# Destination of the ScalarE absolute-value pass in a hand-synchronised L1-distance kernel

A Trainium2 kernel in Tile, reviewed for correctness before it was run.

## The reference

~~~python
import numpy as np
def setup_inputs():
    batch, dim = 1024, 4096
    return {
        "x": np.random.randn(batch, dim).astype(np.float32),
        "y": np.random.randn(batch, dim).astype(np.float32),
        "axis": -1,
    }
def reference(x: np.ndarray, y: np.ndarray, axis: int) -> np.ndarray:
    return np.sum(np.abs(x - y), axis=axis).astype(np.float32)
import numpy as _np_drawn
_drawn = setup_inputs
def setup_inputs():
    _np_drawn.random.seed(254050287)
    return _drawn()
~~~

## The kernel before

This version passed the check below.

~~~python
from contextlib import ExitStack
import concourse.bass as bass
import concourse.tile as tile
from concourse import mybir
from concourse._compat import with_exitstack
F32 = mybir.dt.float32
ABS = mybir.ActivationFunctionType.Abs
AX = mybir.AxisListType.X
F32 = mybir.dt.float32
ABS = mybir.ActivationFunctionType.Abs
AX = mybir.AxisListType.X
PIECES = [1728, 1024, 640, 384, 320]
HALVES = [2048, 2048]
class Entry:
    def __init__(self, nc):
        self.nc = nc
    def put(self, emit, before="UnconditionalBranch"):
        nc = self.nc
        hook = nc.inst_callbacks[-1]
        lower = nc._always_lower_symbolic_ap
        nc.remove_inst_callback(hook)
        nc._always_lower_symbolic_ap = False
        here = nc.cur_bb.bb.instructions
        n = len(here)
        try:
            emit()
        finally:
            nc._always_lower_symbolic_ap = lower
            nc.push_inst_callback(hook)
        here = nc.cur_bb.bb.instructions
        main = nc.main_func.blocks[0].instructions
        while len(here) > n:
            mine = here.pop(n)
            first = next(i for i, x in enumerate(main) if x.engine == mine.engine and x.opcode == before)
            main.insert(first, mine)
    def at_end(self, emit):
        nc = self.nc
        hook = nc.inst_callbacks[-1]
        here = nc.cur_bb.bb.name
        done = []
        def closing(ins):
            if done or nc.cur_bb.bb.name == here or ins.engine != mybir.EngineType.Pool:
                return
            mine = [x.opcode for x in nc.cur_bb.bb.instructions if x.engine == mybir.EngineType.SP]
            if mine.count("EventSemaphore") < 2:
                return
            done.append(ins)
            emit()
        nc.remove_inst_callback(hook)
        nc.push_inst_callback(closing)
        nc.push_inst_callback(hook)
@with_exitstack
def kernel_body(ctx, tc, x, y, axis, out):
    nc = tc.nc
    P = nc.NUM_PARTITIONS
    R, C = x.shape
    K = R // P
    xr = x.rearrange("(p k) c -> p k c", p=P, k=K)
    yr = y.rearrange("(p k) c -> p k c", p=P, k=K)
    orr = out.rearrange("(p k) -> p k", p=P, k=K)
    assert sum(PIECES) == C and sum(HALVES) == C
    n_part = len(PIECES) - 1
    n2 = len(HALVES)
    H = K // 2
    entry = Entry(nc)
    put = entry.put
    def sbuf(name, shape):
        return nc.alloc_sbuf_tensor(name, shape, F32, align_bytes=256).ap()
    xa = sbuf("xa_rows", [P, H, C])
    xb = sbuf("xb_rows", [P, H, C])
    yb = sbuf("yb_rows", [P, H, C])
    ro = sbuf("ro_sums", [P, K])
    half = sbuf("half_sums", [P, 2, n2])
    last = sbuf("last_piece", [P, n_part + PIECES[-1]])
    s_first = tc.alloc_semaphore("s_first")
    s_xb = tc.alloc_semaphore("s_xb")
    s_row = [tc.alloc_semaphore(f"s_row{k}") for k in range(H - 1)]
    s_piece = [tc.alloc_semaphore(f"s_piece{i}") for i in range(len(PIECES))]
    s_sub = tc.alloc_semaphore("s_sub")
    s_act = tc.alloc_semaphore("s_act")
    s_end = tc.alloc_semaphore("s_end")
    s_out = nc.alloc_semaphore("s_out")
    for r in (slice(0, 1), slice(1, H)):
        put(lambda: nc.sync.dma_start(out=xa[:, r, :], in_=xr[:, r, :]).then_inc(s_first, 16), before="Drain")
    put(lambda: nc.scalar.dma_start(out=yb, in_=yr[:, 0:H, :]).then_inc(s_first, 16))
    put(lambda: nc.sync.dma_start(out=xb[:, 0:H - 1, :], in_=xr[:, H:K - 1, :]).then_inc(s_xb, 16))
    for k in range(H - 1):
        put(lambda: nc.sync.wait_ge(s_sub, k + 1))
        put(lambda: nc.sync.dma_start(out=yb[:, k, :], in_=yr[:, H + k, :]).then_inc(s_row[k], 16))
    o = 0
    for i, w in enumerate(PIECES):
        c = slice(o, o + w)
        put(lambda: nc.sync.dma_start(out=xb[:, H - 1, c], in_=xr[:, K - 1, c]).then_inc(s_piece[i], 16))
        if i == 0:
            put(lambda: nc.sync.wait_ge(s_sub, H))
        put(lambda: nc.sync.dma_start(out=yb[:, H - 1, c], in_=yr[:, K - 1, c]).then_inc(s_piece[i], 16))
        o += w
    count = [0, 0]
    def sub(tx, ty, waits):
        for s, v in waits:
            put(lambda: nc.vector.wait_ge(s, v))
        put(lambda: nc.vector.tensor_sub(out=tx, in0=tx, in1=ty).then_inc(s_sub, 1))
        count[0] += 1
    def absum(tx, to, sem):
        put(lambda: nc.scalar.wait_ge(s_sub, count[0]))
        put(lambda: nc.scalar.activation(tx, tx, ABS, accum_out=to).then_inc(sem, 1))
        count[1] += sem is s_act
    for k in range(H):
        sub(xa[:, k, :], yb[:, k, :], [(s_first, 48)] if k == 0 else [])
        absum(xa[:, k, :], ro[:, k:k + 1], s_act)
    sub(xb[:, 0, :], yb[:, 0, :], [(s_xb, 16), (s_row[0], 16)])
    absum(xb[:, 0, :], ro[:, H:H + 1], s_act)
    for k in (1, 2):
        o = 0
        for i, w in enumerate(HALVES):
            c = slice(o, o + w)
            sub(xb[:, k, c], yb[:, k, c], [(s_row[k], 16)] if i == 0 else [])
            absum(xb[:, k, c], half[:, k - 1, i:i + 1], s_act)
            o += w
    done56 = count[1]
    o = 0
    for i, w in enumerate(PIECES):
        c = slice(o, o + w)
        tx, ty = xb[:, H - 1, c], yb[:, H - 1, c]
        if i == 2:
            put(lambda: nc.vector.wait_ge(s_act, done56))
            put(lambda: nc.vector.reduce_sum(out=ro[:, K - 3:K - 1], in_=half, axis=AX).then_inc(s_end, 1))
        if i < n_part:
            sub(tx, ty, [(s_piece[i], 32)])
            absum(tx, last[:, i:i + 1], s_end)
        else:
            put(lambda: nc.vector.wait_ge(s_piece[i], 32))
            put(lambda: nc.vector.tensor_sub(out=last[:, n_part:n_part + w], in0=tx, in1=ty).then_inc(s_end, 1))
            put(lambda: nc.vector.wait_ge(s_end, n_part + 2))
            put(lambda: nc.vector.reduce_sum(out=ro[:, K - 1:K], in_=last, axis=AX, apply_absolute_value=True).then_inc(s_end, 1))
        o += w
    put(lambda: nc.sync.wait_ge(s_end, n_part + 3))
    put(lambda: nc.sync.dma_start(out=orr, in_=ro).then_inc(s_out, 16))
    entry.at_end(lambda: nc.sync.wait_ge(s_out, 16).then_inc(s_out, -16))
_INS = ['x', 'y', 'axis']
_OUTS = [((1024,), 'float32')]
_NUMBERS = {'axis': -1}
def kernel(**inputs):
    import numpy as _np
    import concourse.bacc as _bacc
    import concourse.tile as _tile
    from concourse import mybir as _mybir
    from concourse.bass_utils import run_bass_kernel_spmd as _run
    nc = _bacc.Bacc("TRN2", target_bir_lowering=False, num_devices=1)
    arrays, args = {}, []
    for name in _INS:
        if name in _NUMBERS:
            args.append(_NUMBERS[name])
            continue
        a = _np.ascontiguousarray(inputs[name])
        if a.dtype.kind in "iu":
            a = a.astype(_np.int64)
        arrays[f"in_{name}_dram"] = a
        args.append(nc.dram_tensor(f"in_{name}_dram", a.shape, _mybir.dt.from_np(a.dtype), kind="ExternalInput").ap())
    for i, (shape, dtype) in enumerate(_OUTS):
        dt = _mybir.dt.from_np(_np.dtype(dtype))
        args.append(nc.dram_tensor(f"out_{i}_dram", shape, dt, kind="ExternalOutput").ap())
    with _tile.TileContext(nc) as tc:
        kernel_body(tc, *args)
    r = _run(nc, [arrays], core_ids=[0])
    got = tuple(r.results[0][f"out_{i}_dram"] for i in range(len(_OUTS)))
    return got[0]
~~~

## The change

The kernel subtracts `y` from `x` on VectorE. ScalarE then takes the absolute value and sums each row through `accum_out`. Only the accumulated sum is used, so the elementwise result no longer goes back over the difference in SBUF. It goes to one scratch tensor in PSUM, `abs_rows`, which all activations share, because ScalarE reaches PSUM with less latency than SBUF and each activation should therefore cost less.

~~~diff
--- before.py
+++ after.py
@@ -70,8 +70,9 @@
     xb = sbuf("xb_rows", [P, H, C])
     yb = sbuf("yb_rows", [P, H, C])
     ro = sbuf("ro_sums", [P, K])
     half = sbuf("half_sums", [P, 2, n2])
+    absd = nc.alloc_psum_tensor("abs_rows", [P, C], F32).ap()
     last = sbuf("last_piece", [P, n_part + PIECES[-1]])
     s_first = tc.alloc_semaphore("s_first")
     s_xb = tc.alloc_semaphore("s_xb")
     s_row = [tc.alloc_semaphore(f"s_row{k}") for k in range(H - 1)]
@@ -102,9 +103,9 @@
         put(lambda: nc.vector.tensor_sub(out=tx, in0=tx, in1=ty).then_inc(s_sub, 1))
         count[0] += 1
     def absum(tx, to, sem):
         put(lambda: nc.scalar.wait_ge(s_sub, count[0]))
-        put(lambda: nc.scalar.activation(tx, tx, ABS, accum_out=to).then_inc(sem, 1))
+        put(lambda: nc.scalar.activation(absd[:, 0:tx.shape[-1]], tx, ABS, accum_out=to).then_inc(sem, 1))
         count[1] += sem is s_act
     for k in range(H):
         sub(xa[:, k, :], yb[:, k, :], [(s_first, 48)] if k == 0 else [])
         absum(xa[:, k, :], ro[:, k:k + 1], s_act)
~~~

## The check

The check is the build for the chip, then a run in the instruction-level simulator with its race detector on. The run must end, and the outputs must be finite and agree with the reference within bounds. The ways it can end:

A. it passes
B. a data race: two accesses to the same memory (SBUF, PSUM or DRAM) that nothing orders, a PSUM bank conflict among them
C. a semaphore race: a wait that different increments can meet, or an increment or clear that is not ordered with a wait and can change what the wait sees
D. deadlock or hang: instructions wait on each other for ever, whether the build finds the cycle, the simulator stops, or the run times out
E. NaN or inf turns up in an output or on the way
F. wrong values: finite, but they differ from the reference by more than the check allows
G. a read of memory that was never written or still holds another tile's data, or an access out of bounds
H. the build refuses the kernel: no space, an operand or instruction that the hardware rules do not allow, or a check of the builder such as low-precision accumulation
I. the chip stops the program with an error

## The review, before the run

The numbers are P=128, R=1024, K=8, H=4 and C=4096.

**Scratch `absd` (least trust).** The only writer is `nc.scalar.activation(absd[:, 0:tx.shape[-1]], tx, ABS, accum_out=to)`. There are 4 + 1 + 4 + 4 = 13 such instructions, of widths 4096 (five), 2048 (four), 1728, 1024, 640 and 384. All start at column 0, so each overwrites bytes of the one before.

The wait between them, `nc.scalar.wait_ge(s_sub, count[0])`, covers VectorE's subtraction and not the activation just before. No ScalarE instruction waits on `s_act` or `s_end`, so these write-after-write pairs are ordered by the engine's queue alone. The old in-place form gave every activation its own output, so this overlap is new.

The PSUM page of the Trainium skill calls the ScalarE queue strict FIFO. The VectorE page of the Trainium skill documents the same-engine hazard as read-after-write, and says ordered same-engine edges need no semaphore in the compiler. Nothing reads `absd`, so no read-after-write exists here. A detector that demands a completion semaphore for every same-engine overlap would still object, and that is the main risk.

**PSUM banks.** `absd` spans all eight banks. There is no matmul, and VectorE reads and writes only SBUF (`xa`, `xb`, `yb`, `half`, `last`, `ro`). Without a matmul, a bank collision needs a second engine, so none can occur. Written-bits matter only to TensorE.

**Space and legality.**
- `[P, C]` fp32 is 16 KiB per partition, exactly the whole PSUM; no other PSUM tensor or pool is opened.
- A 4096-element free size equals ScalarE's stated PSUM maximum.
- The dtype is 4 bytes wide, as PSUM writes require, and DMA and GpSimd never touch the tensor.
- SBUF is unchanged: three 64 KiB row buffers plus about 1.3 KiB of small tensors, inside the usable 208 KiB.

**Shapes.** `tx` is `[P, w]` in every call: a full row, a half or a piece. `absd[:, 0:w]` therefore matches. `put` emits at once, so the lambdas capture the current `tx` and `to`.

**Consumers of the old output.** No code reads `|x-y|` back from `xa` or `xb`. The final piece skips `absum`: it subtracts into `last[:, n_part:]` and reduces with `apply_absolute_value=True`. Its first four columns are non-negative sums, so the absolute value leaves them alone.

**Inputs to ScalarE.** Each activation waits for the matching `s_sub` count, 1 to 13. `xa` and `xb` rows are loaded once, so no DMA overwrites a row ScalarE is reading. `yb` is reloaded only after `nc.sync.wait_ge(s_sub, k + 1)`, or `H` for the last row, and ScalarE does not read `yb`.

**Semaphores, unchanged.**
- `s_first`: three DMAs give 48, and VectorE waits for 48.
- `s_act`: nine increments, and `done56` is 9, so `half` is complete before its reduction.
- `s_end`: four piece activations, the `half` reduction and the last subtraction make 6 = `n_part + 2`. The final reduction makes 7, which the output DMA waits for. No other set of increments can reach 6 or 7.
- Both PSUM write and accumulator output belong to the activation that carries `.then_inc(sem, 1)`. The chain ending at 7 covers every ScalarE instruction before the store, because VectorE waits for `s_act` 9 before the `half` reduction.

**Uninitialised reads.** PSUM starts as NaN but is never read. `half`, `ro` and `last` are fully written before use: `ro` columns 0–4 by ScalarE, 5–6 and 7 by VectorE.

**Numerics.** The accumulated values come from the same function, input and fp32 accumulation, so sums are unaffected.

The change keeps every cross-engine edge and adds only an unread scratch written by one in-order engine.

Chances: A 56%, B 33%, C 1%, D 1%, E 1%, F 1%, G 1%, H 5%, I 1%.
Forecast: A.

## The result

The version failed with a data race.

~~~text
RaceCondition: Single-core race (core 0)
WRITE(abs_rows) without proper synchronization with prior op WRITE(abs_rows) which is Activation instruction #2, but this WRITE is only synchronized with Activation instructions through #0.
Prior Instruction I-79 : ACT Activation wait:S[s_sub]>=1 out=[dt.float32@abs_rows_set:[[4096, 128], [1, 4096]], dt.float32@ro_sums_set:[[8, 128], [1, 1]]] in=[dt.float32@xa_rows_set:[[16384, 128], [1, 4096]], 0, 1, 0] func=ActivationFunctionType.Abs  update:S[s_act]++1
Current Instruction I-82 : ACT Activation wait:S[s_sub]>=2 out=[dt.float32@abs_rows_set:[[4096, 128], [1, 4096]], dt.float32@ro_sums_set+1:[[8, 128], [1, 1]]] in=[dt.float32@xa_rows_set+4096:[[16384, 128], [1, 4096]], 0, 1, 0] func=ActivationFunctionType.Abs  update:S[s_act]++1
~~~

## The repair

A later version passed the same check. Against the failing version:

~~~diff
--- before.py
+++ after.py
@@ -71,7 +71,7 @@
     yb = sbuf("yb_rows", [P, H, C])
     ro = sbuf("ro_sums", [P, K])
     half = sbuf("half_sums", [P, 2, n2])
-    absd = nc.alloc_psum_tensor("abs_rows", [P, C], F32).ap()
+    absd = nc.alloc_psum_tensor("abs_piece", [P, C], F32).ap()
     last = sbuf("last_piece", [P, n_part + PIECES[-1]])
     s_first = tc.alloc_semaphore("s_first")
     s_xb = tc.alloc_semaphore("s_xb")
@@ -102,9 +102,9 @@
             put(lambda: nc.vector.wait_ge(s, v))
         put(lambda: nc.vector.tensor_sub(out=tx, in0=tx, in1=ty).then_inc(s_sub, 1))
         count[0] += 1
-    def absum(tx, to, sem):
+    def absum(tx, to, sem, out=None):
         put(lambda: nc.scalar.wait_ge(s_sub, count[0]))
-        put(lambda: nc.scalar.activation(absd[:, 0:tx.shape[-1]], tx, ABS, accum_out=to).then_inc(sem, 1))
+        put(lambda: nc.scalar.activation(tx if out is None else out, tx, ABS, accum_out=to).then_inc(sem, 1))
         count[1] += sem is s_act
     for k in range(H):
         sub(xa[:, k, :], yb[:, k, :], [(s_first, 48)] if k == 0 else [])
@@ -128,7 +128,7 @@
             put(lambda: nc.vector.reduce_sum(out=ro[:, K - 3:K - 1], in_=half, axis=AX).then_inc(s_end, 1))
         if i < n_part:
             sub(tx, ty, [(s_piece[i], 32)])
-            absum(tx, last[:, i:i + 1], s_end)
+            absum(tx, last[:, i:i + 1], s_end, absd[:, c])
         else:
             put(lambda: nc.vector.wait_ge(s_piece[i], 32))
             put(lambda: nc.vector.tensor_sub(out=last[:, n_part:n_part + w], in0=tx, in1=ty).then_inc(s_end, 1))
~~~

## Which parts matter

Each of these was run through the same check:

- only the part of the repair at lines 74 to 74 (from `absd = nc.alloc_psum_tensor("abs_rows", [P, C], F32).ap()`) of the failing version: failed with a data race ("RaceCondition: Single-core race (core 0) / WRITE(abs_piece) without proper synchronization with prior op WRITE(abs_piece) which is Activation instruction #2, but this WRITE is only synchronized with Activation instructions through #0. / Prior Instruction I-79 : ACT Activation wait:S[s_sub]>=1 out=[dt.float32@abs_piece_set:[[4096, 128], [1, 4096]], dt.float32@ro_sums_set:[[8, 128], [1, 1]]] in=[dt.float32@xa_rows_set:[[16384, 128], [1, 4096]], 0, 1, 0] func=ActivationFunctionType.Abs  update:S[s_act]++1")
- only the part of the repair at lines 105 to 107 (from `def absum(tx, to, sem):`) of the failing version: passed the check

## Why

**The fault.** The line `absd = nc.alloc_psum_tensor("abs_rows", [P, C], F32).ap()` makes one scratch tensor. The line `nc.scalar.activation(absd[:, 0:tx.shape[-1]], tx, ABS, accum_out=to).then_inc(sem, 1)` sends all 13 activations to it, and every slice starts at column 0. Any two of them therefore write common bytes. Before the change each activation wrote back over its own `tx`, and no two of those slices overlap.

The only wait in front of an activation is `nc.scalar.wait_ge(s_sub, count[0])`. VectorE's subtractions increment `s_sub`, so the wait says that the input is ready. It says nothing about earlier activations unless VectorE had itself waited for one.

**How the message comes about.** I-79 waits for `S[s_sub]>=1` and accumulates into column 0 of `ro_sums`. It is the `k = 0` trip of `for k in range(H)`. I-82 waits for `S[s_sub]>=2`, reads `xa_rows_set+4096` and accumulates into `ro_sums_set+1`. It is the `k = 1` trip. Both write `[1, 4096]` of `abs_rows` from offset 0.

VectorE's first subtraction waits for `s_first` at 48. Its second has an empty wait list, `[(s_first, 48)] if k == 0 else []`. Reaching `s_sub` 2 thus carries no knowledge that I-79 finished. I-79 does increment `s_act`, but ScalarE never waits for it. VectorE first waits for `s_act` at `done56` = 9, in the piece loop at `i == 2`.

The detector does not credit the engine's queue order for this pair, so it reports two unordered writes. It stopped at the first pair. Later pairs, such as the pieces among themselves, have the same shape: they increment `s_end`, and no later activation waits for it.

**The repair.**
- The new `absum`, with `out=None` and `tx if out is None else out`, is the decisive part. Applied alone it passed. Every activation is then in place again and `absd` is allocated but never written.
- The call `absum(tx, last[:, i:i + 1], s_end, absd[:, c])` is not needed for the pass. It keeps PSUM for the four pieces that use `absum`, at columns 0–1728, 1728–2752, 2752–3392 and 3392–3776. These are disjoint, so none of these four writes needs ordering against another. Alone it was not run, and it could not work, since the failing `absum` takes three arguments.
- Renaming the tensor to `abs_piece` does nothing. Alone it failed with the same race under the new name.

This is a cure and not a silencing: after the full repair no two activations write the same bytes. The price is that the nine full-row and half-row activations write to SBUF again.

Keeping the shared scratch and making each activation wait for the completion of the previous one would be another route. `s_end` as it stands would not serve for the pieces, because VectorE's `half` reduction also increments it and may do so before a piece's activation has finished. Not run.

**Not settled.** The runs do not show how the tool numbers instructions, so the meaning of "#2" and "through #0" beyond "not known to be finished" is open. Nor do they show whether any order of the two writes could change a result.

## On a chip

Harm to the output is unlikely: no line reads `abs_rows`, and the sums go through `accum_out` to distinct columns, so whichever write lands last does not matter; this rests on the code. Whether the two writes could really land out of order is not shown, though the Trainium skill's page "ScalarE: Activation LUTs" measures back-to-back activations as overlapping by about 93 ns, so the next one can start before the previous one ends.

## The review in hindsight

The review found the exact place and the exact mechanism. It wrote "No ScalarE instruction waits on `s_act` or `s_end`, so these write-after-write pairs are ordered by the engine's queue alone" and named a detector that objects as "the main risk". It then gave B 33% and forecast A.

The step that went wrong is the weight given to "Nothing reads `absd`, so no read-after-write exists here". The sentence is true, and it shows that no value is lost. The check asks something else: whether anything orders two accesses to the same memory. Strict FIFO issue and the compiler's treatment of same-engine edges were taken to stand for the detector's rule, and no line of the kernel confirmed that.

The code gave that assumption no support. In the version that passed, no two instructions of one engine write the same bytes without a wait, so its pass gave no evidence that queue order counts. Its last reduction even waits for VectorE's own work: `nc.vector.wait_ge(s_end, n_part + 2)` needs 6, and two of those six increments are VectorE's. That is a read-after-write case, but it shows the kernel not leaning on queue order. By the review's own account the overlap was new, and no line closed the suspicion.

The remaining checks (semaphore counts, PSUM size, shapes, numerics) are not contradicted by the runs.

## What to carry to other kernels

When a change points several instructions of one engine at a shared scratch, look for a wait that carries the completion of the earlier write. This simulator's race detector did not accept queue order for a ScalarE write-after-write pair, even though nothing reads the bytes. For a wait on another engine's semaphore, check that the chain of waits behind that increment reaches the completion of the earlier instruction. Separate destinations, in place or in disjoint columns, took this write-after-write pair away in the passing versions. Every other pair of accesses still has to be checked, and in PSUM two engines collide on a shared bank and quadrant even at disjoint columns.
